# A change to a kernel

A Trainium2 kernel in raw Bass. Each change is traced through the code before it is run; then its result is given, and at the end why.

## The inputs

From the reference program:

~~~python
D_MODEL = 1024
BATCH = 1
SEQ = 1024
DEPTH = 2
N_MIXERS = 3
NORM_EPS = 1e-6
ROPE_THETA = 10000.0
RET_HEADS = 4
RET_QK_DIM = D_MODEL // RET_HEADS
RET_V_DIM = 2 * D_MODEL // RET_HEADS
RET_CHUNK = 128
LRU_WIDTH = -(-(4 * D_MODEL // 3) // 256) * 256
LRU_BLOCKS = 8
LRU_BLOCK_W = LRU_WIDTH // LRU_BLOCKS
LRU_C = 8.0
CONV_WIDTH = 4
SWA_HEAD_DIM = 64
SWA_Q_HEADS = D_MODEL // SWA_HEAD_DIM
SWA_KV_HEADS = 4
SWA_GROUP = SWA_Q_HEADS // SWA_KV_HEADS
SWA_WINDOW = 128
SWA_BLOCK = 128
FFN_HIDDEN = -(-(8 * D_MODEL // 3) // 256) * 256
N_RET = len(range(0, DEPTH, N_MIXERS))
N_LRU = len(range(1, DEPTH, N_MIXERS))
N_SWA = len(range(2, DEPTH, N_MIXERS))
kernel_name = 'hybrid_retention_rglru_swa_sink_decoder'
~~~

The reference program's inputs, by name, type and shape:

~~~text
x: float32 [1, 1024, 1024]
positions: int32 [1, 1024]
mix_norm: float32 [2, 1024]
ffn_norm: float32 [2, 1024]
final_norm: float32 [1024]
ret_w_in: float32 [1, 1024, 6144]
ret_w_out: float32 [1, 2048, 1024]
lru_w_in: float32 [1, 1024, 3072]
lru_conv_w: float32 [1, 4, 1536]
lru_conv_b: float32 [1, 1536]
lru_w_r: float32 [1, 8, 192, 192]
lru_b_r: float32 [1, 8, 192]
lru_w_i: float32 [1, 8, 192, 192]
lru_b_i: float32 [1, 8, 192]
lru_lambda: float32 [1, 1536]
lru_w_out: float32 [1, 1536, 1024]
swa_w_qkv: float32 [0, 1024, 1536]
swa_b_qkv: float32 [0, 1536]
swa_sinks: float32 [0, 16]
swa_w_out: float32 [0, 1024, 1024]
swa_b_out: float32 [0, 1024]
ffn_w_gu: float32 [2, 1024, 5632]
ffn_w_down: float32 [2, 2816, 1024]
~~~

## The kernel

This version passes the check below. Parts that the changes do not touch are left out, as marked.

~~~python
from collections import namedtuple
from contextlib import ExitStack
import concourse.bass as bass
from concourse import mybir
from concourse.alu_op_type import AluOpType as ALU
ACT = mybir.ActivationFunctionType
AX_X = mybir.AxisListType.X
F32 = mybir.dt.float32
F32R = mybir.dt.float32r
I32 = mybir.dt.int32
P = 128
D = 1024
# ... lines 13 to 15 left out
BANK = 512
EPS = 1e-6
HEADS = 4
DK = D // HEADS
DV = 2 * D // HEADS
# ... lines 21 to 30 left out
ITEMS = HEADS * N_CHUNKS
# ... lines 32 to 47 left out
PRODUCTS = 7
F_UNITS, F_MM, F_EV, F_SUMS = 2 * PRODUCTS + 4, 2 * PRODUCTS + 18, 10 + 16, 8
TILES = 4
G_UP = TILES * PRODUCTS
# ... lines 52 to 66 left out
IN_UNITS = 24
OUT_UNITS = 64
PROJECTED = 7 * IN_UNITS
RETENTION = Counts(PROJECTED, PROJECTED, 5 * IN_UNITS, 4 * IN_UNITS, IN_UNITS, 0, 0, 0, 0, 0, IN_UNITS // 2,
                   IN_UNITS // 2)
OUT = RETENTION.after(Counts(OUT_UNITS, OUT_UNITS, 0, 0, 0, 0, 0, 0, 0, 0, OUT_UNITS // 8, OUT_UNITS // 8))
NOTHING = Counts(*[0] * 12)
def counts(pairs, fours):
    return Counts(*(o + p * pairs + f * fours for o, p, f in zip(OUT, OF_PAIR, OF_FOUR)))
RET = -1
FIRST = {RET: NOTHING, 0: counts(0, 0), 1: counts(1, GROUPS_OF_4[0])}
IN_ORDER = ([(kind, h, i) for h, kinds in ((0, "v"), (1, "v"), (0, "qk"), (1, "qk"), (2, "vqk"), (3, "vqk"))
             for kind in kinds for i in ((0, 1) if kind == "v" else (0,))]
            + [("g", h, i) for h in range(HEADS) for i in range(2)])
def in_no(kind, h, i=0):
    return IN_ORDER.index((kind, h, i))
def turned_no(r):
    return sum(IN_ORDER[i][0] in "qk" for i in range(r))
def plain_no(r):
    return r - turned_no(r)
def gate_no(r):
    return r - HEADS * 4
def in_ev(r, e):
    return (EV_FIRST.index((r, e)) if r < 2 else 5 * r + e) + 1
ITEM_PARTS = 4
FIRST_PART = 47
PARTS = {}
for m in range(ITEM_PARTS * ITEMS):
    PARTS.setdefault(FIRST_PART + m * 16 // 9, []).append((m // ITEM_PARTS, m % ITEM_PARTS))
# ... lines 96 to 103 stand in the diff
END_1 = counts(4, sum(GROUPS_OF_4))
def four(layer, g):
    return counts(1 + layer, layer * GROUPS_OF_4[0] + g)
def x_done(nh, s):
    return 5 * TILES + 4 * ((D_A12, D_S4), (D_A22, D_S3))[s // 4][nh] + s % 4 + 1
E_T5, E_T7, E_T6, E_C21, E_C12 = range(5)
UNIT_EV = tuple(range(14)) + (14, 22, 23, 31)
PLACES = [(u, p) for u in range(TILES) for p in range(PRODUCTS)]
PLACES_FIRST = [(u, p) for p in (0, 4, 1, 2, 3) for u in range(2)] + [(u, p) for u in range(2) for p in (5, 6)]
AT = {up: i for i, up in enumerate(PLACES)}
AT_FIRST = {up: i for i, up in enumerate(PLACES_FIRST)}
EV_FIRST = [(0, E_T5), (1, E_T5), (0, E_T7), (0, E_T6), (0, E_C21), (1, E_T7), (1, E_T6), (0, E_C12), (1, E_C21),
            (1, E_C12)]
SUMS_FIRST = [(0, 1), (0, 2), (0, 3), (1, 1), (1, 2), (1, 3), (0, 6), (1, 6)]
FOUR = range(4)
HN_ACT = ([(w, k) for k in FOUR for w in ("Q11h", "q11")] + [(w, k) for k in FOUR for w in ("Q21h", "q21")]
          + [("T1h", 0), ("q12", 0), ("q12", 1), ("T1h", 1), ("T1h", 2), ("q12", 2), ("T1h", 3), ("q12", 3)]
          + [("T3h", k) for k in FOUR] + [("Q22h", k) for k in (0, 1, 3, 2)] + [("T2h", k) for k in FOUR]
          + [("T4h", k) for k in FOUR])
HN_DVE = ([("Q11l", k) for k in FOUR] + [("Q21l", k) for k in FOUR]
          + [("T1", k) for k in FOUR] + [("T1l", 0), ("T1l", 1), ("T3", 0), ("T1l", 2), ("T1l", 3)]
          + [("T3", k) for k in (1, 2, 3)] + [("T2", k) for k in (0, 1, 3, 2)] + [("Q22l", 0)] + [("T3l", k) for k in FOUR]
          + [("Q22l", 1), ("Q22l", 3)] + [("T2l", k) for k in FOUR] + [("Q22l", 2)]
# ... lines 127 to 139 left out
class Tally:
# ... lines 141 to 144 left out
    def end(self, turns):
# ... lines 146 to 154 left out
def build(nc, x, positions, mix_norm, ffn_norm, final_norm, ret_w_in, ret_w_out, lru_w_in, lru_conv_w,
# ... lines 156 to 158 left out
    with ctx:
# ... lines 160 to 226 left out
        o_dram = nc.dram_tensor("attended", (4 * HEADS, P, S), F32, kind="Internal").ap()
# ... lines 228 to 242 left out
        def row_form(h, k, i):
            c = slice(k * 512 + i * P, k * 512 + (i + 1) * P)
            return rows_hi[h][:, c], rows_lo[h][:, c]
        def out_ring(w):
            return wo[w % RING][0][:], wo[w % RING][1][:]
        def bank(e, a=0, n=BANK):
            return ps[:, (e % 8) * BANK + a:(e % 8) * BANK + a + n]
# ... lines 250 to 351 left out
        f_mm, f_ev, f_t, f_sig = sem("f_mm"), sem("f_ev"), sem("f_t"), sem("f_sig")
# ... lines 353 to 368 left out
        def _(sp):
            def x_blocks(first, end):
                for s in range(first, end):
# ... lines 372 to 386 left out
            def in_rows(r):
                kind, h, i = IN_ORDER[r]
                a = {"q": h * DK, "k": D + h * DK, "v": 2 * D + h * DV + i * 2 * P,
                     "g": 2 * D + HEADS * DV + h * DV + i * 2 * P}[kind]
# ... lines 391 to 439 left out
                spilled(r + 1)
                if it:
                    sp.wait_ge(r_ot, 2 * it)
                sp.dma_start(v_raw[:].rearrange("p (d n) -> p d n", d=4),
                             tokens(in_dram[2 * r:2 * r + 4], 4, c * ITEM, ITEM)).then_inc(r_vin, 16)
            def store_o(it):
                h, c = divmod(it, N_CHUNKS)
                sp.wait_ge(r_oc, 2 * it + 2)
                sp.dma_start(tokens(o_dram[4 * h:4 * h + 4], 4, c * ITEM, ITEM),
                             o_raw[:].rearrange("p (d n) -> p d n", d=4)).then_inc(r_ost, 16)
            def load_rows(q):
                half, h = divmod(q, HEADS)
                if q >= 3:
                    sp.wait_ge(r_rl, q - 1 if q > 4 else q - 2)
                else:
                    sp.wait_ge(r_ot, 2 * ITEMS)
                    sp.wait_ge(r_rope, 12 * 2 * HEADS)
                    sp.wait_ge(r_o, 2 * ITEMS)
                sp.wait_ge(r_ost, 16 * N_CHUNKS * (h + 1))
                r = in_no("g", h)
                spilled(r)
                spilled(r + 1)
                for src, dst in zip((o_dram[4 * h:4 * h + 4], in_dram[2 * r:2 * r + 4]), o_and_g(q)):
# ... lines 463 to 469 stand in the diff
                    sp.wait_ge(f_wready, PROJECTED + w - 8 + 1)
                f_load(w % 8, ret_w_out[0][k * P:(k + 1) * P, nh * 512:(nh + 1) * 512])
            def x_again(half):
                for s in range(4 * half, 4 * half + 4):
                    sp.dma_start(X[:, s * D:(s + 1) * D], x[0, s * P:(s + 1) * P, :]).then_inc(x_back[half], 16)
            def retention():
                x_blocks(0, 4)
                rows_0, rows_1 = in_rows(0), in_rows(1)
                for i in (0, 3):
                    f_load(i, rows_0[i])
                    f_load(4 + i, rows_1[i])
                x_blocks(4, SB)
                for i in (1, 2):
                    f_load(i, rows_0[i])
                for i in (1, 2):
                    f_load(4 + i, rows_1[i])
                sp.dma_start(pos[:], positions.to_broadcast([P, S])).then_inc(pos_in, 16)
                sp.dma_start(invf[:], inv_freq).then_inc(pos_in, 16)
                sp.dma_start(mask[:], causal[:, 0:SCORE_N]).then_inc(mask_in, 16)
                sp.dma_start(gam[:].rearrange("p (h n) -> p h n", h=HEADS), decay.rearrange("h p n -> p h n"))\
                  .then_inc(decay_in, 16)
                in_weights(2, 12)
                in_weights(3, 14)
                spill(0)
                spill(1)
                for r in range(2, IN_UNITS):
                    for p in range(PRODUCTS):
                        if p == 2 and r > 2:
                            spill(r - 1)
                        if r == 6 and p == 2:
                            load_v(0)
                            load_qk(0)
                        if p == 5 and r + 2 < IN_UNITS:
                            in_weights(r + 2, PRODUCTS * (r + 1))
                        for it, part in PARTS.get(PRODUCTS * r + p, ()):
                            if part == 1 and it + 1 < ITEMS:
                                load_qk(it + 1)
                            if part == 3:
                                if it + 1 < ITEMS:
                                    load_v(it + 1)
                                store_o(it)
                        if r == IN_UNITS - 2 and p == 6:
                            load_rows(0)
                            load_rows(1)
                            load_rows(2)
                        if r == IN_UNITS - 1 and p == 3:
                            for w in range(4):
                                out_weight(w)
                for w in range(4, 8):
                    out_weight(w)
# ... lines 520 to 531 stand in the diff
            retention()
            def ffn(layer):
                def tile_rows_of(f, u):
                    return [rows(ffn_w_gu[layer], kh, up * FFN + (f + u) * P)
                            for up, kh in ((0, 0), (1, 0), (1, 1), (0, 1))]
                def down_rows(f, nh):
                    return ffn_w_down[layer][f * P:(f + 1) * P, nh * 512:(nh + 1) * 512]
                def tile_ahead(n, f, after_four):
                    for i, src in enumerate(tile_rows_of(f, 0)):
                        if after_four:
                            sp.wait_ge(f_wready, n.units - 2 * PRODUCTS + 2 * D_S3 + 2)
                        else:
                            sp.wait_ge(f_wready, n.units - F_UNITS + 2 * PRODUCTS + i + 1)
                        f_load(i, src)
                def pair(n, f, first=False, last=False):
                    if first:
                        for i, src in enumerate(tile_rows_of(f, 0)):
                            if layer == 0:
                                sp.wait_ge(f_wready, n.units - 8 + i + 1)
                            f_load(i, src)
                    else:
                        tile_ahead(n, f, not last)
                    for i, src in enumerate(tile_rows_of(f, 1)):
# ... lines 555 to 619 left out
            sp.wait_ge(f_mm, LAST_FOUR.mm + G_UP)
# ... lines 621 to 634 left out
            sp.wait_ge(f_mm, LAST.mm + AT[1, 0] + 1)
# ... lines 636 to 650 left out
        def _(pool):
# ... lines 652 to 856 left out
            def out_lower(w):
                hi, lo_ = out_ring(w)
                pool.wait_ge(f_whi, PROJECTED + w + 1)
# ... lines 860 to 866 left out
            pool.wait_ge(f_mm, LAST_FOUR.mm + G_UP)
# ... lines 868 to 900 left out
        def _(pe):
            def free(e):
                pe.wait_ge(psum_free, e - 7)
            def three(o, l_hi, l_lo, r_hi, r_lo, start, stop, begins=False, onto=False):
                m = nc.tensor.matmul(o, l_hi, r_hi, start=start, stop=False, skip_group_check=onto)
                if begins:
                    m.then_inc(w_begun, 1)
                nc.tensor.matmul(o, l_hi, r_lo, start=False, stop=False, skip_group_check=onto)
                return nc.tensor.matmul(o, l_lo, r_hi, start=False, stop=stop, skip_group_check=onto)
            def rows_unit(j, u, kh, banks):
                pe.wait_ge(w_ready, u + 1)
                for kk in range(4):
                    w = slice((j % RING) * 512 + kk * P, (j % RING) * 512 + (kk + 1) * P)
                    for hf in range(2):
                        r = slice((kh * 4 + kk) * S + hf * 512, (kh * 4 + kk) * S + (hf + 1) * 512)
                        m = three(bank(banks[hf]), w_hi[:, w], w_lo[:, w], h_hi[:, r], h_lo[:, r],
# ... lines 917 to 919 left out
            def cols_unit(j, u, k, nk, l_hi, l_lo, at, e0, base, ready=None):
                pe.wait_ge(w_ready, u + 1)
                w = slice((j % RING) * 512, (j % RING + 1) * 512)
                for s in range(SB):
# ... lines 924 to 928 left out
                    m = three(bank(e0 + s), l_hi[:, c:c + P], l_lo[:, c:c + P], w_hi[:, w], w_lo[:, w],
# ... lines 930 to 936 left out
            def out_by_halves(n, nk, u0, at, ready, between):
                for half in range(2):
                    for nh in range(2):
                        for k in range(nk):
# ... lines 941 to 943 left out
                            w_h, w_l = out_unit(j)
                            for i in range(4):
# ... lines 946 to 951 left out
                                m = three(bank(b), *at(half * 4 + i, k), w_h, w_l,
# ... lines 953 to 956 left out
            def norm_and_tile(u0, banks):
# ... lines 958 to 974 left out
                def products(i):
# ... lines 976 to 984 left out
                    m = three(bank(banks[hf]), w_hi[:, w], w_lo[:, w], h_hi[:, r], h_lo[:, r],
# ... lines 986 to 1042 left out
            def product(n, u, p, at=AT, there=lambda k: None):
                j, form = at[u, p], H_OF[p]
                w_h, w_l = f_unit(j)
                pe.wait_ge(f_wready, n.units + j + 1)
                for k in range(4):
                    there(k)
                    w, r = slice(k * P, (k + 1) * P), h_cut(form, k)
                    m = three(f_bank(u, p), w_h[:, w], w_l[:, w], H_hi[:, r], H_lo[:, r],
                              p < 4 and k == 0, k == 3, onto=p >= 4)
                m.then_inc(f_mm, 1)
# ... lines 1053 to 1114 left out
            def ffn(layer):
# ... lines 1116 to 1124 left out
                def down(n, nh, k, s, w, added=None, first=False):
# ... lines 1126 to 1132 left out
                    w_h, w_l = f_unit(2 * PRODUCTS + (2 * nh + k if w is None else 2 * k + nh), w is not None)
                    return three(ps[:, b * BANK:(b + 1) * BANK], fa_hi[:, at:at + P], fa_lo[:, at:at + P],
                                 w_h, w_l, k == 0, k == CT - 1)
# ... lines 1136 to 1144 left out
                def down_product(n, p):
                    for j in range(2):
                        w_h, w_l = f_unit(G_UP + 2 * p + j)
                        pe.wait_ge(f_wready, n.units + G_UP + 2 * p + j + 1)
                        pe.wait_ge(f_ready, n.rdy + (2 * p + j + 1 if p < 2 else D_RDY[p]))
                        for i in range(4):
# ... lines 1151 to 1155 left out
                            m = three(ps[:, b * BANK:(b + 1) * BANK], fa_hi[:, at:at + P], fa_lo[:, at:at + P],
                                      w_h, w_l, j == 0 and D_ONTO[p] is None, j == 1, onto=D_ONTO[p] is not None)
                            if j or i == 3:
                                m.then_inc(f_mm, 1)
                def pair(n, first=False, last=False):
# ... lines 1161 to 1166 left out
                    if last:
                        for k in range(CT):
                            pe.wait_ge(f_wready, n.units + 2 * PRODUCTS + 2 * k + 2)
                            for s in range(4):
                                acted(n, k, s)
                                for nh in range(2):
                                    m = down(n, nh, k, s, True)
                                    if k == CT - 1:
                                        m.then_inc(f_mm, 1)
                        for s in range(4, SB):
                            for nh in range(2):
# ... lines 1178 to 1180 left out
                                m.then_inc(f_mm, 1)
                        return
                    for nh in range(2):
                        for k in range(CT):
                            pe.wait_ge(f_wready, n.units + 2 * PRODUCTS + 2 * nh + k + 1)
                            for s in range(SB):
# ... lines 1187 to 1189 left out
                                if k or s == SB - 1:
                                    m.then_inc(f_mm, 1)
# ... lines 1192 to 1201 left out
            def in_product(r, p):
# ... lines 1203 to 1214 left out
                w_h, w_l = f_unit(j)
                pe.wait_ge(f_wready, j + 1)
                for k in range(4):
                    w, h = slice(k * P, (k + 1) * P), h_cut(form, k)
                    m = three(in_bank(r, p), w_h[:, w], w_l[:, w], H_hi[:, h], H_lo[:, h],
                              p < 4 and k == 0, k == 3, onto=p >= 4)
                m.then_inc(f_mm, 1)
            def keys_and_scores(it):
# ... lines 1223 to 1229 left out
                if c < N_CHUNKS - 1:
                    for d in range(2):
                        for blk in range(CHUNK):
                            at = d * ITEM + blk * P
                            m = nc.tensor.transpose(bank(4, (d * CHUNK + blk) * P, P), k_raw[:, at:at + P], ident[:])
                    m.then_inc(r_keys, 1)
                at = 0
                for blk, n in SCORES:
                    for d in range(2):
                        k_h, k_l = item_rows((ik_hi, ik_lo), d, blk)
                        q = slice(d * ITEM + blk * P, d * ITEM + blk * P + n)
                        m = three(bank(5, at, n), k_h, k_l, iq_hi[:, q], iq_lo[:, q], d == 0, d == 1)
                    at += n
                m.then_inc(r_scored, 1)
            def values_turned(it):
# ... lines 1245 to 1249 left out
                for blk in range(CHUNK):
                    for d in range(4):
                        m = nc.tensor.transpose(bank(4 + blk, d * P, P),
                                                v_raw[:, d * ITEM + blk * P:d * ITEM + (blk + 1) * P], ident[:])
                    m.then_inc(r_vt, 1)
            def outputs_and_state(it):
# ... lines 1256 to 1260 left out
                for blk in range(CHUNK):
                    o = bank(4 + blk)
                    for key in range(blk + 1):
                        a = KEYS_AT[key] + (blk - key) * P
                        m = three(o, sc_hi[:, a:a + P], sc_lo[:, a:a + P], half_of(iv_hi, key), half_of(iv_lo, key),
                                  key == 0, c == 0 and key == blk)
                    if c:
                        for d in range(2):
                            m = three(o, *item_rows((iq_hi, iq_lo), d, blk), half_of(st_hi, d), half_of(st_lo, d),
                                      False, d == 1)
                    m.then_inc(r_o, 1)
                if c == N_CHUNKS - 1:
                    return
                for d in range(2):
                    for blk in range(CHUNK):
                        m = three(bank(6 + d), *item_rows((kt_hi, kt_lo), d, blk), half_of(iv_hi, blk),
                                  half_of(iv_lo, blk), c == 0 and blk == 0, blk == CHUNK - 1, onto=c > 0)
                    m.then_inc(r_s, 1)
            def outputs_turned(it):
                for blk in range(CHUNK):
                    pe.wait_ge(r_on, 2 * it + blk + 1)
                    for d in range(4):
                        m = nc.tensor.transpose(bank(4 + blk, d * P, P),
                                                o_part[:, blk * 512 + d * P:blk * 512 + (d + 1) * P], ident[:])
                    m.then_inc(r_ot, 1)
# ... lines 1286 to 1292 stand in the diff
                        pe.wait_ge(r_rl, half * HEADS + h + 1)
                    for i in range(4):
                        if w == 0:
                            if i == 0:
# ... lines 1297 to 1314 stand in the diff
            pe.wait_ge(ident_ready, 2)
            pe.wait_ge(vec_in, 16 * 7)
            nc.tensor.transpose(ps[:, 0:P], vec[:], ident[:]).then_inc(vec_T, 1)
            for i in range(7):
                transposes(RET, i)
            pe.wait_ge(cols_ready, 1)
            first_products(RET)
            for r in range(2, IN_UNITS):
                for p in range(PRODUCTS):
                    in_product(r, p)
                    for it, part in PARTS.get(PRODUCTS * r + p, ()):
                        if part == 0:
                            keys_and_scores(it)
                        elif part == 1:
                            values_turned(it)
                        elif part == 2:
                            outputs_and_state(it)
                        else:
                            outputs_turned(it)
            out_rows()
            ffn(0)
            def lru_into(u0, base, e0, first=False):
                for tile in range(GT):
# ... lines 1338 to 1342 left out
            def lru_gates(g, base, e0, u_hi, u_lo):
                pe.wait_ge(wri_ready, 2 * g + 2)
                for hf in range(2):
# ... lines 1346 to 1351 left out
                    def meets(tile, kt, start, stop):
                        for m_i in range(2):
# ... lines 1354 to 1356 left out
                            m = three(bank(e), *operands(tile, m_i, kt), start, stop)
                            if stop:
                                m.then_inc(psum_full, 1)
                    def halves_meet():
                        for m_i in range(2):
                            a_w, a_wl, a_u, a_ul = operands(0, m_i, 1, slice(0, 64))
                            b_w, b_wl, b_u, b_ul = operands(2, m_i, 1, slice(64, P))
                            a, b = bank(event(0, m_i)), bank(event(2, m_i))
# ... lines 1365 to 1399 left out
            for first, n in ((0, 4), (4, 2), (6, 2)):
                for k in range(GT):
# ... lines 1402 to 1405 left out
                    for s in range(first, first + n):
# ... lines 1407 to 1410 left out
                        m = three(bank(e), a_hi[:, c:c + P], a_lo[:, c:c + P], w_hi[:, w], w_lo[:, w],
# ... lines 1412 to 1431 left out
        def _(act):
# ... lines 1433 to 1441 left out
            def root(first, end, turn):
                act.wait_ge(n_var, turn)
                nc.scalar.activation(rstd[:, first:end], ssq[:, first:end],
# ... lines 1445 to 1524 left out
            def multiplied(n, j):
                act.wait_ge(f_mm, n.mm + UNIT_EV[j - 3] + 1)
            def first_term(n, u, at=AT):
                act.wait_ge(f_mm, n.mm + at[u, 0] + 1)
                nc.scalar.activation(r3(u % 2), f_bank(u, 0), ACT.Copy).then_inc(f_t, 1)
            def silu_1(n, u, at=AT):
                act.wait_ge(f_mm, n.mm + at[u, 4] + 1)
# ... lines 1532 to 1548 left out
            def norm_by_halves_act(layer, ahead=lambda w: None):
# ... lines 1550 to 1552 left out
                (_, _, turn_a), (_, _, turn_b) = norm_turns(0 if layer == RET else n)
# ... lines 1554 to 1564 left out
                def unit(j):
                    act.wait_ge(f_mm, c.mm + j - 3 + 1)
# ... lines 1567 to 1603 left out
                        upper(H_Q11, k)
                    plain(0)
                    plain(1)
                    for k in (0, 1, 2):
                        upper(H_Q21, 4 + k)
                    plain(2)
                    plain(3)
                    upper(H_Q21, 7)
                    first_term(c, 0, AT_FIRST)
                    for s in (6, 7):
                        act.wait_ge(x_in[s], 16)
                        square_rows(s, 0, t_b[:, t_cut(s - 4)])
                    for k in FOUR:
                        plain(4 + k)
                    unit(3)
                    first_term(c, 1, AT_FIRST)
                    scaled_last()
                    act.wait_ge(n_sq, SB)
                    from_sum(H_T1, 0, t_a, "T1")
                    q_12(0)
                    q_12(1)
                    from_sum(H_T1, 1, t_a, "T1")
                else:
# ... lines 1627 to 1633 stand in the diff
                            added(act, n, half, s)
# ... lines 1635 to 1641 stand in the diff
                    ahead(48)
                    for k in FOUR:
                        from_bank(H_hi[:, h_cut(H_Q11, k)], k)
                        if k == 0:
                            act.wait_ge(n_sq, sq + 8)
                        from_bank(t_q[:, t_cut(k)], k)
                        ahead(49 + k)
                    for s in range(4, SB):
                        added(act, n, 0, s)
                        square_rows(s, 0, r3(s))
                    ahead(55)
                    for k in FOUR:
                        from_bank(H_hi[:, h_cut(H_Q21, k)], 4 + k)
                        if k == 0:
                            act.wait_ge(n_sq, sq + 12)
                        from_bank(r3(4 + k), 4 + k)
                        ahead(56 + k)
                    ahead(OUT_UNITS)
                    if layer == 0:
                        for j in range(3):
                            w_round_first(c, j)
                    for s in range(4, SB):
                        added(act, n, 1, s)
# ... lines 1665 to 1694 left out
                for u in range(2):
                    if layer == RET:
                        act.wait_ge(f_mm, AT_FIRST[u, 4] + 1)
# ... lines 1698 to 1703 left out
            def in_first_term(r):
                act.wait_ge(f_mm, PRODUCTS * r + 1)
                act.wait_ge(r_spill[r % 2], 64 * (r // 2))
                nc.scalar.activation(r3(r % 2), in_bank(r, 0), ACT.Copy).then_inc(f_t, 1)
            def in_first_quarter(r):
                act.wait_ge(f_mm, PRODUCTS * r + 5)
# ... lines 1710 to 1725 left out
            def item_keys(it):
                if it % N_CHUNKS < N_CHUNKS - 1:
                    act.wait_ge(r_keys, chunks_before(it) + 1)
                    nc.scalar.activation(kt_hi[:], bank(4), ACT.Copy).then_inc(r_kth, 1)
# ... lines 1730 to 1734 left out
            def item_values(it):
                act.wait_ge(decay_in, 16)
                for blk in range(CHUNK):
                    act.wait_ge(r_vt, 2 * it + blk + 1)
                    nc.scalar.activation(half_of(iv_hi, blk), bank(4 + blk), ACT.Copy, scale=decayed(it, blk, 0))\
                        .then_inc(r_vh, 1)
            def item_squares(it):
                act.wait_ge(r_ost, 16 * it)
                for blk in range(CHUNK):
                    act.wait_ge(r_o, 2 * it + blk + 1)
                    nc.scalar.activation(o_raw[:, blk * 512:(blk + 1) * 512], bank(4 + blk), ACT.Square,
                                         scale=decayed(it, blk, 1), accum_out=ssq[:, blk:blk + 1]).then_inc(r_osq, 1)
                act.wait_ge(r_osq, 2 * it + 2)
                nc.scalar.activation(rstd[:, 0:CHUNK], ssq[:, 0:CHUNK], ACT.Sqrt, bias=eps, scale=1.0 / DV)\
                    .then_inc(r_root, 1)
                if it % N_CHUNKS < N_CHUNKS - 1:
                    for d in range(2):
                        act.wait_ge(r_s, 2 * chunks_before(it) + d + 1)
                        nc.scalar.activation(half_of(st_hi, d), bank(6 + d), ACT.Copy).then_inc(r_sth, 1)
            def item_turned(it):
                for blk in range(CHUNK):
                    act.wait_ge(r_ot, 2 * it + blk + 1)
                    nc.scalar.activation(o_raw[:].rearrange("p (d n) -> p d n", d=4)[:, :, blk * P:(blk + 1) * P],
                                         bank(4 + blk).rearrange("p (d n) -> p d n", d=4), ACT.Copy).then_inc(r_oc, 1)
# ... lines 1759 to 1765 stand in the diff
                    act.wait_ge(r_ot, 2 * ITEMS)
                    act.wait_ge(r_rope, 12 * 2 * HEADS)
                elif w == 1:
                    act.wait_ge(r_ost, 16 * ITEMS)
                elif w == 2:
                    act.wait_ge(f_mm, PROJECTED - 1)
                else:
                    act.wait_ge(f_mm, PROJECTED + w - 2)
                act.wait_ge(f_in[w % 8], 16 * (IN_UNITS // 2 + w // 8 + 1))
                nc.scalar.activation(out_ring(w)[0], f_in_raw(w % 8), ACT.Copy).then_inc(f_whi, 1)
            def projected():
                for j in range(11, 17):
                    act.wait_ge(f_mm, j - 2)
                    if j < 14:
                        w_round_first(NOTHING, j)
                    else:
                        tile_round(NOTHING, j)
                for r in range(2, IN_UNITS):
                    kind = IN_ORDER[r][0]
                    for p in range(PRODUCTS):
                        j = PRODUCTS * r + p
                        if p == 0:
                            in_first_term(r)
                        if j + 3 < PROJECTED:
                            act.wait_ge(f_mm, j + 1)
# ... lines 1791 to 1822 left out
            def out_ahead(end, done=[3]):
                for w in range(done[0], end):
                    if w in ROWS_AT:
                        rows_upper(ROWS_AT[w])
                    out_round(w)
                done[0] = max(done[0], end)
# ... lines 1829 to 1849 left out
            def ffn(layer):
                def pair(n, last=False):
                    def ahead(j):
                        if last and 2 * PRODUCTS <= j < F_UNITS:
                            if j >= 2 * PRODUCTS + CT:
                                multiplied(n, j - CT)
                            w_round(n, j, True)
                        elif j < F_UNITS:
                            multiplied(n, j)
                            w_round(n, j)
                        elif not last:
                            multiplied(n, j)
                            w_round(n, j)
                    act.wait_ge(f_mm, n.mm)
                    w_round(n, 2)
                    first_term(n, 0)
                    ahead(3)
                    ahead(4)
                    ahead(5)
                    ahead(6)
                    silu_1(n, 0)
                    ahead(7)
                    ahead(8)
                    ahead(9)
# ... lines 1874 to 1876 left out
                    ahead(10)
                    act_round(n, 0, 1)
                    for j in (11, 12, 13):
                        ahead(j)
                    silu_1(n, 1)
                    ahead(14)
                    ahead(15)
                    if last:
                        ahead(16)
                        ahead(17)
# ... lines 1887 to 1889 left out
                    for j in (18, 19) if last else (16, 17, 18, 19):
                        ahead(j)
                def group(n, last=False):
                    def used(j):
                        if j < G_UP:
                            act.wait_ge(f_mm, n.mm + j + 1)
                        else:
                            act.wait_ge(f_mm, d_mm(n, (j - G_UP) // 2, (j - G_UP) % 2))
                    def ahead(j):
                        if last and j >= G_UNITS:
                            return
                        used(j - 3)
                        if j < G_UP:
                            tile_round(n, j)
                        elif j < G_UNITS:
                            down_round(n, (j - G_UP) // 2, (j - G_UP) % 2)
                        else:
                            tile_round(n.after(OF_FOUR), j - G_UNITS)
# ... lines 1908 to 1911 left out
                    def upper_both(form):
                        act.wait_ge(f_mm, d_mm(n, form - 2, 1))
# ... lines 1914 to 1918 left out
                    act.wait_ge(f_mm, n.mm)
                    tile_round(n, 2)
                    for u in range(TILES):
                        b = PRODUCTS * u
                        first_term(n, u)
                        for j in range(3, 7):
                            ahead(b + j)
                        silu_1(n, u)
                        for j in range(7, 10):
                            ahead(b + j)
                        upper(D_A12 if u >= 2 else D_A11, u % 2)
                        silu_2(n, u)
                    for form in (D_S2, D_S1, D_S3, D_A22, D_S4):
                        ahead(G_UP + 2 * form - 1)
                        ahead(G_UP + 2 * form)
                        upper_both(form)
                    for j in range(G_UNITS - 1, G_UNITS + 2):
                        ahead(j)
# ... lines 1937 to 1969 left out
            def gate_chain(g, base, e0, y_hi, early=0):
                def gates(i):
                    tile = GATE_TILES[i % GT]
                    full(base + e0 + 2 * i)
                    nc.scalar.activation(r_buf[i], bank(e0 + 2 * i), ACT.Sigmoid,
# ... lines 1975 to 1978 left out
                    nc.scalar.activation(i_buf[i % 3], bank(e0 + 2 * i + 1), ACT.Sigmoid,
# ... lines 1980 to 2034 left out
            for s, _, turn in norm_turns(4):
# ... lines 2036 to 2049 left out
        def _(dve):
# ... lines 2051 to 2057 left out
            def inverse_root(n, first, end, turn):
                if n == 0:
                    dve.wait_ge(n_sq_dve, end)
                dve.wait_ge(n_sq, end if n == 0 else 16 * n - 8 + (2 * end if n % 2 else 12 if first else 16))
                TT(ssq[:, first:end], ssq[:, first:end], ssq[:, 8 + first:8 + end], ALU.add).then_inc(n_var, 1)
                dve.wait_ge(n_root, turn)
                nc.vector.reciprocal(rstd[:, first:end], rstd[:, first:end]).then_inc(n_rstd, 1)
# ... lines 2065 to 2128 left out
            def add(e, le, s, nh):
                c = slice(s * D + nh * 512, s * D + (nh + 1) * 512)
                full(e)
                TT(X[:, c], bank(le), X[:, c], ALU.add).then_inc(psum_free, 1)
            def norm_by_halves(layer):
                g0 = C_MIX if layer == RET else C_FFN + layer * 8
                fulls, n = 16 * (layer + 1), 0 if layer == RET else 2 * layer + 1
                (_, _, turn_a), (_, _, turn_b) = norm_turns(n)
# ... lines 2137 to 2145 left out
                def adds(half, nh):
                    for i in range(4):
                        e = by_halves(n, nh, half * 4 + i)
                        if layer == 0:
                            out_add(half, nh, i)
# ... lines 2151 to 2232 left out
                plain(H_Q22, 0, 12, "Q22h")
                for k in FOUR:
                    lower(H_T3, k, t_b, "T3h")
                plain(H_Q22, 1, 13, "Q22h")
                plain(H_Q22, 3, 15, "Q22h")
                for k in FOUR:
                    lower(H_T2, k, t_a, "T2h")
                plain(H_Q22, 2, 14, "Q22h")
                t_4(0)
                t_4(1)
                for k in FOUR:
                    dve.wait_ge(hn_dve, hn_at(HN_DVE, "T4", k, layer))
                    lower(H_T4, k, t_a, "T4h")
                    if k == 0:
                        first_sum(layer, 0, E_T5)
                    if k < 2:
                        t_4(k + 2)
            def first_sum(layer, u, e):
                n, p = FIRST[layer], {E_T5: 1, E_T7: 2, E_T6: 3}[e]
                dve.wait_ge(f_mm, n.mm + AT_FIRST[u, p] + 1)
                if e == E_T5:
                    dve.wait_ge(f_t, n.t + u + 1)
                else:
# ... lines 2256 to 2262 stand in the diff
                else:
                    dve.wait_ge(psum_full, 8 * half + 4 * nh + i + 1)
                at = (4 * half + i) * D + nh * 512
                TT(X[:, at:at + 512], bank(i + (4 if w == 31 else 0)), X[:, at:at + 512], ALU.add).then_inc(psum_free, 1)
            def in_sum(r, e):
                p = (1, 2, 3)[e]
                t = r3(r % 2)
                dve.wait_ge(f_mm, PRODUCTS * r + p + 1)
                if e:
                    dve.wait_ge(f_ev, in_ev(r, e - 1))
                else:
                    dve.wait_ge(f_t, r + 1)
                TT(t, in_bank(r, p), t, ALU.add).then_inc(f_ev, 1)
            def in_less(r, e, mm):
                c = in_parts(r)[1 if e == E_C21 else 2]
                dve.wait_ge(f_mm, mm)
                dve.wait_ge(f_ev, in_ev(r, E_T6))
                if r >= 2:
                    dve.wait_ge(r_spill[(r - 1) % 2], 64 * ((r - 1) // 2 + 1))
                TT(c, r3(r % 2), in_bank(r, 1 if e == E_C21 else 2), ALU.subtract).then_inc(f_ev, 1)
            def first_pair_up():
                def less_(u, e):
                    in_less(u, e, AT_FIRST[u, 5 if e == E_C21 else 6] + 1)
# ... lines 2286 to 2294 left out
            def turned(r, first, end):
# ... lines 2296 to 2300 left out
                def one(n, out, a, b, op, needs=0):
                    if first < n <= end:
# ... lines 2303 to 2305 left out
                if first == 0:
# ... lines 2307 to 2309 left out
                    dve.wait_ge(f_mm, PRODUCTS * r + 5)
# ... lines 2311 to 2331 left out
            def item_keys(it):
                dve.wait_ge(mask_in, 16)
                dve.wait_ge(r_scored, it + 1)
                TT(score[:], bank(5, 0, SCORE_N), mask[:], ALU.mult).then_inc(r_mask, 1)
                if it % N_CHUNKS < N_CHUNKS - 1:
                    dve.wait_ge(r_kth, chunks_before(it) + 1)
                    TT(kt_lo[:], bank(4), kt_hi[:].bitcast(F32), ALU.subtract).then_inc(r_kt, 1)
# ... lines 2339 to 2343 left out
            def item_values(it):
                for blk in range(CHUNK):
                    dve.wait_ge(r_vh, 2 * it + blk + 1)
                    STT(half_of(iv_lo, blk), bank(4 + blk), decayed(it, blk, 0), half_of(iv_hi, blk).bitcast(F32),
                        ALU.mult, ALU.subtract).then_inc(r_v, 1)
            def item_outputs(it):
# ... lines 2350 to 2352 left out
                for blk in range(CHUNK):
                    TS(half_of(o_part, blk), bank(4 + blk), decayed(it, blk, 1), rstd[:, blk:blk + 1],
                       ALU.mult, ALU.mult).then_inc(r_on, 1)
                if it % N_CHUNKS < N_CHUNKS - 1:
                    for d in range(2):
                        n = 2 * chunks_before(it) + d + 1
                        dve.wait_ge(r_sth, n)
                        TT(half_of(st_lo, d), bank(6 + d), half_of(st_hi, d).bitcast(F32), ALU.subtract)\
                            .then_inc(r_st, 1)
            def rows_gated(q):
                o, g = o_and_g(q)
                dve.wait_ge(r_rin[ROWS_IN[q]], 32 * ROWS_IN[:q + 1].count(ROWS_IN[q]))
                TT(o, o, g, ALU.mult).then_inc(r_gated, 1)
            def rows_lower(q):
                dve.wait_ge(r_rh, q + 1)
                TT(rows_lo[q % HEADS][:], o_and_g(q)[0], rows_hi[q % HEADS][:].bitcast(F32), ALU.subtract)\
                    .then_inc(r_rl, 1)
            def projected():
                first_pair_up()
                for r in range(2, IN_UNITS):
                    turn = IN_ORDER[r][0] in "qk"
                    for p in range(PRODUCTS):
# ... lines 2375 to 2382 left out
                                turned(r, 2, 6)
                        elif p == 6:
                            in_less(r, E_C12, j + 1)
                        turn_arguments(r, p)
                        if j == FIRST_PART - 1:
                            item_lower(0)
                        for it, part in PARTS.get(j, ()):
                            if part == 0:
                                item_keys(it)
                            elif part == 1:
                                item_values(it)
                            elif part == 2:
                                item_outputs(it)
                            elif it + 1 < ITEMS:
                                item_lower(it + 1)
                        if p == 6 and turn:
                            turned(r, 6, 9)
                        if p == 0 and IN_ORDER[r - 1][0] in "qk":
                            turned(r - 1, 9, 12)
                        if r == IN_UNITS - 1:
                            if p in (2, 3):
                                rows_gated(p - 2)
                            elif p == 5:
                                rows_lower(0)
                rows_lower(1)
            def out_rows():
                for q in (2, 3):
                    rows_gated(q)
                    rows_lower(q)
                for i in range(4):
                    out_add(0, 0, i)
                for q in (4, 5, 6):
                    rows_gated(q)
                    rows_lower(q)
                for i in range(4):
                    out_add(0, 1, i)
                rows_gated(7)
                rows_lower(7)
            def first_tiles_up(layer):
                n = FIRST[layer]
                def multiplied(u, p):
                    dve.wait_ge(f_mm, n.mm + AT_FIRST[u, p] + 1)
                def up_1(u):
                    multiplied(u, 5)
                    dve.wait_ge(f_ev, ev_at(n, u, E_T6, True))
                    if u:
                        dve.wait_ge(f_act, n.act + 1)
                    TT(r3(6), r3(u), f_bank(u, 1), ALU.subtract).then_inc(f_ev, 1)
                def act_1(u):
                    dve.wait_ge(f_ev, ev_at(n, u, E_C21, True))
                    dve.wait_ge(f_sig, n.sig + u + 1)
                    TT(r3(2 + u), r3(2 + u), r3(6), ALU.mult).then_inc(f_act, 1)
                def gate_2(u):
                    multiplied(u, 6)
                    TT(r3(7), r3(u), f_bank(u, 2), ALU.subtract).then_inc(f_ev, 1)
                def act_2(u):
                    dve.wait_ge(f_sig, n.sig + 2 + u + 1)
                    TT(r3(4 + u), r3(4 + u), r3(u), ALU.mult).then_inc(f_act, 1)
                def split(u, half):
                    at = u * S + half * 512
                    dve.wait_ge(f_rounded, n.rnd + 2 * u + half + 1)
                    TT(fa_lo[:, at:at + 512], r3((2, 4)[half] + u), fa_hi[:, at:at + 512].bitcast(F32), ALU.subtract)\
# ... lines 2445 to 2462 left out
            def ffn(layer):
                def tile(n, u, split, behind=lambda: None):
                    evs = n.ev + 5 * u
                    def multiplied(p):
                        dve.wait_ge(f_mm, n.mm + AT[u, p] + 1)
# ... lines 2468 to 2491 left out
                def pair(n, first=False, last=False, between=lambda: None):
# ... lines 2493 to 2500 left out
                    for nh in range(2):
                        for s in range(SB):
                            dve.wait_ge(f_mm, n.mm + 2 * PRODUCTS + nh * 9 + s + 2)
                            f_add(s, nh, s)
                def group(n, amid=lambda: None):
# ... lines 2506 to 2529 left out
                    def adds(p):
                        hf, nh = D_TO[p]
                        for i in range(4):
                            dve.wait_ge(f_mm, d_mm(n, p, 1, i))
# ... lines 2534 to 2689 left out
            step.end(GROUPS - 1)
# ... lines 2691 to 2713 left out
            for s in range(SB):
                for nh in range(2):
                    dve.wait_ge(f_mm, LAST.mm + 2 * PRODUCTS + 2 * s + nh + 1)
# ... lines 2717 to 2723 left out
def constants():
    import numpy as np
    freq = np.float32(10000.0) ** (-np.arange(P, dtype=np.float32) * np.float32(2.0) / np.float32(DK))
    log_gamma = np.log1p(-(2.0 ** (-5.0 - np.arange(HEADS, dtype=np.float64))))
# ... lines 2728 to 2748 left out
~~~

## The check

Each version is built for the chip and then run in the instruction-level simulator with its race detector on. The run must end, and the outputs must be finite and agree with the reference within bounds. A version can fail by a data race, a semaphore race, a deadlock, NaN or inf, wrong values, a read of memory that it has not written, or a refusal by the build. The simulator fills memory that was never written with NaN and refuses most reads of bytes that still belong to an earlier tile.

## Change 1, to the kernel above

~~~diff
--- before.py
+++ after.py
@@ -96,8 +96,10 @@
 def chunks_before(it):
     return it // N_CHUNKS * (N_CHUNKS - 1) + it % N_CHUNKS
 TURNS = {44: range(4), 51: range(4, 8)}
+def out_place(w):
+    return (0, w // 4 % 2, w // 8, w % 4) if w < 32 else (1, w // 16 % 2, w // 4 % HEADS, w % 4)
 ROWS_IN = (0, 1, 2, 0, 1, 0, 1, 0)
-ROWS_AT = {5: 2, 9: 3, 22: 4, 26: 5, 30: 6, 35: 7}
+ROWS_AT = {8: 2, 14: 3, 20: 4, 24: 5, 28: 6, 35: 7}
 END_0 = counts(1, GROUPS_OF_4[0])
 LAST_FOUR = counts(1, GROUPS_OF_4[0] - 1)
 NEXT_TO_LAST, LAST = counts(2, sum(GROUPS_OF_4)), counts(3, sum(GROUPS_OF_4))
@@ -463,7 +465,8 @@
                     sp.dma_start(dst.rearrange("p (d n) -> p d n", d=4), tokens(src, 4, half * 512, 512))\
                       .then_inc(r_rin[ROWS_IN[q]], 16)
             def out_weight(w):
-                nh, k = w // 16 % 2, w % 16
+                _, nh, h, k = out_place(w)
+                k += 4 * h
                 if w < 8:
                     sp.wait_ge(f_wready, PROJECTED - (0 if w >= 4 else PRODUCTS))
                 else:
@@ -520,12 +523,12 @@
                 spill(IN_UNITS - 1)
                 load_rows(3)
                 for w in range(8, OUT_UNITS):
-                    if w in (10, 18, 32, 36):
-                        load_rows({10: 4, 18: 5, 32: 6, 36: 7}[w])
-                    if w == 14:
+                    if w in (18, 24, 30, 33):
+                        load_rows({18: 4, 24: 5, 30: 6, 33: 7}[w])
+                    if w == 18:
                         sp.wait_ge(r_rl, 3)
                         x_again(0)
-                    if w == 42:
+                    if w == 38:
                         sp.wait_ge(r_rl, 7)
                         x_again(1)
                     out_weight(w)
@@ -1286,7 +1289,8 @@
             def out_rows():
                 last = IN_UNITS - 1
                 for w in range(OUT_UNITS):
-                    half, nh, h, k = w // 32, w // 16 % 2, w // 4 % HEADS, w % 4
+                    half, nh, h, k = out_place(w)
+                    first, end = h + k == 0, (h, k) == (HEADS - 1, 3)
                     w_h, w_l = out_ring(w)
                     pe.wait_ge(f_wready, PROJECTED + w + 1)
                     if nh == 0 and k == 0:
@@ -1297,18 +1301,18 @@
                                 pe.wait_ge(r_c11, plain_no(last) + 1)
                             else:
                                 pe.wait_ge(f_ev, in_ev(last, (None, E_C21, E_C12, E_T6)[i]))
-                        elif w == 16:
+                        elif w == 4:
                             if i < 2:
                                 pe.wait_ge(r_oc, 2 * ITEMS)
                             else:
                                 pe.wait_ge(r_st, 2 * (N_CHUNKS - 1) * HEADS)
-                        elif w % 16 == 0:
+                        elif first:
                             pe.wait_ge(psum_free, (w - 32) // 2 + i + 1)
-                        m = three(bank(i + (4 if w // 16 == 1 else 0)), *row_form(h, k, i), w_h, w_l,
-                                  w % 16 == 0, w % 16 == 15)
+                        m = three(bank(i + (4 if nh > half else 0)), *row_form(h, k, i), w_h, w_l,
+                                  first, end)
                         if i == 3:
                             m.then_inc(f_mm, 1)
-                        elif w % 16 == 15:
+                        elif end:
                             m.then_inc(psum_full, 2 if i == 2 else 1)
                     for i in TURNS.get(w, ()):
                         transposes(0, i)
@@ -1627,7 +1631,7 @@
                     if layer == 1:
                         for j in range(3):
                             w_round_first(c, j)
-                    ahead(20)
+                    ahead(31)
                     load_sqrt()
                     for half in range(2):
                         for s in range(4):
@@ -1635,7 +1639,7 @@
                             if half:
                                 act.wait_ge(n_sq, sq + s + 1)
                             square_rows(s, half, junk(s))
-                            ahead(22 + 2 * s if half == 0 else 37 + s)
+                            ahead(32 + s if half == 0 else 37 + s)
                         ahead(36)
                     ahead(41)
                     root(0, 4, turn_a)
@@ -1759,7 +1763,7 @@
             def rows_upper(q):
                 half, h = divmod(q, HEADS)
                 act.wait_ge(r_gated, q + 1)
-                act.wait_ge(f_mm, PROJECTED + 20 + 4 * h if half else PROJECTED - (0 if h >= 2 else 4))
+                act.wait_ge(f_mm, PROJECTED + 8 * h + 8 if half else PROJECTED - (0 if h >= 2 else 4))
                 nc.scalar.activation(rows_hi[h][:], o_and_g(q)[0], ACT.Copy).then_inc(r_rh, 1)
             def out_round(w):
                 if w == 0:
@@ -2256,7 +2260,7 @@
                     dve.wait_ge(f_ev, ev_at(n, u, E_T5 if e == E_T7 else E_T7, True))
                 TT(r3(u), f_bank(u, p), r3(u), ALU.add).then_inc(f_ev, 1)
             def out_add(half, nh, i):
-                w = 32 * half + 16 * nh + 15
+                w = ((27, 31), (47, 63))[half][nh]
                 dve.wait_ge(x_back[half], 64)
                 if i == 3:
                     dve.wait_ge(f_mm, PROJECTED + w + 1)
~~~

### Trace

1. The diff, hunk by hunk:
 - `out_place(w)` is new. For w < 32 it gives half 0, nh = w//4%2, h = w//8, k = w%4; otherwise half 1, nh = w//16%2, h = w//4%4.
 - `ROWS_AT` moves q2..q6 to w = 8, 14, 20, 24, 28; q7 stays at 35.
 - `out_weight` takes nh and row block 4h+k from `out_place`.
 - The SP loop moves `load_rows(4..7)` to w = 18, 24, 30, 33, `x_again(0)` to 18 and `x_again(1)` to 38.
 - PE `out_rows` gets new indices, `first`/`end` flags, the bank 4-7 waits at w = 4, and bank choice `nh > half`.
 - ACT: `ahead(20)` becomes `ahead(31)`, and `ahead(22 + 2 * s` becomes `ahead(32 + s`.
 - `rows_upper` waits for `f_mm` at PROJECTED + 8h + 8 in half 1.
 - `out_add` takes w from ((27, 31), (47, 63)).

2. Coverage of `out_place`. w 0-3 is (nh0, h0), 4-7 (nh1, h0), 8-11 (nh0, h1), 24-27 (nh0, h3), 28-31 (nh1, h3). w 32-47 is nh0 and 48-63 is nh1, each with h 0..3. Every (half, nh, h, k) appears once. `out_weight(13)` gives nh 1, h 1, k 1, so row block 5 and columns 512-1023. PE at w = 13 uses `row_form(1, 1, i)` with ring slot 13 % RING, which is the matching block.

3. PSUM groups. Half 0 nh0 fills banks 0-3 and nh1 fills banks 4-7, open together. `start` is true at w = 0 and w = 4, `stop` at w = 27 and w = 31. The Trainium skill's PSUM page says `first_mm` clears bits only in the bank it writes, so four-bank sets that are disjoint do not clear each other. In half 1, `nh > half` is never true, so banks 0-3 serve both groups, with starts at 32 and 48. No group loses its partial sum.

4. Are banks 4-7 free at w = 4? i 0 and 1 wait `r_oc` at 2*ITEMS, the ACT copies out of banks 4 and 5 from the last `outputs_turned`. i 2 and 3 wait `r_st` at 2*(N_CHUNKS-1)*HEADS, the last subtract out of banks 6 and 7. The same conditions used to stand at w = 16, and none of their producers depends on an output unit. The earlier position is covered.

5. Bank reuse in half 1. At w = 32 the wait is `psum_free` >= i+1, the add of (0, 0, i). At w = 48 it is 8+i+1, after eight half-0 adds and then (1, 0, i). The counts match the order of the adds.

6. Row buffers. Does `rows_upper(4)` overwrite `rows_hi[0]` while it is still read? Head h is last read in half 0 at w = 8h+7. `f_mm` rises once per w at i == 3, so PROJECTED + 8h + 8 means exactly that w = 8h+7 is done. `rows_lower` follows through `r_rh`. PE waits for `r_rl` at w = 0, 8, 16, 24 (values 1..4) and 32, 36, 40, 44 (5..8), always before the first use of that head. That overwrite is guarded.

7. `out_add` targets. The nh0 group of half 0 ends at w = 27. For i < 3 the wait is `psum_full` and for i == 3 it is `f_mm` >= PROJECTED + 28. The value is right for the data. It is also twelve units later than the former PROJECTED + 16, so the queues that sit behind this wait need tracing.

8. DVE order. Its `out_rows` has no hunk. It runs `rows_gated`/`rows_lower` for q 2 and 3, then `for i in range(4): out_add(0, 0, i)`, and only then `for q in (4, 5, 6)`. Thus `r_gated` reaches 4 (q 0..3) and its fifth increment comes after `out_add(0, 0, 3)`, whose wait is `f_mm` >= PROJECTED + 28.

9. ACT order. `out_ahead` walks w from 3 and runs `rows_upper(ROWS_AT[w])` before `out_round(w)`. `ahead(31)` covers w = 3..30 before any square of X. First trips: `out_round(3)` waits `f_mm` >= PROJECTED + 1, which is w = 0 done. At w = 8 `rows_upper(2)` waits `r_gated` >= 3, which arrives from q 2. At w = 14 `rows_upper(3)` waits for 4, which arrives from q 3, since `load_rows(3)` is issued before SP's w = 8 with `r_rl` >= 1. At w = 20 `rows_upper(4)` waits `r_gated` >= 5.

10. Can `r_gated` reach 5? It needs DVE past `out_add(0, 0, 3)`, so PE must finish w = 27. PE at w = 27 waits `f_wready` >= PROJECTED + 28. Pool's `out_lower(27)` waits `f_whi` >= PROJECTED + 28. `f_whi` rises by one per `out_round`, and ACT has issued rounds only through w = 19, giving PROJECTED + 20. PE therefore runs w = 0..19 and stops at w = 20 on `f_wready` >= PROJECTED + 21. ACT waits for DVE, DVE for PE, PE for Pool, Pool for ACT.

11. Could an omitted line break the cycle? The printed `rows_gated` is where `r_gated` is raised, once per q in printed order, and the i == 3 wait does not depend on the `psum_full` base. The ACT and VectorE queues are strict FIFO in the Trainium skill's PSUM page, so neither can step past its wait. In the earlier code `out_add(0, 0, 3)` needed only w = 15 and `rows_upper(4)` stood before w = 22, so DVE was through its adds before ACT asked for q 4; that slack is now negative, 27 against 20.

12. Remaining places. SP at w = 18 runs `load_rows(4)` (`r_rl` >= 2) and `x_again(0)` (`r_rl` >= 3), both reachable. SP at w = 24 runs `load_rows(5)`, which waits `r_rl` >= 4; q 3's lower part supplies it. SP then stalls at w = 28 on `f_wready` >= PROJECTED + 21, a consequence of the cycle. No race appears among the units that do run.

13. Weighing. Addresses, banks, flags and overwrite guards follow the new order correctly. The certain fault is the unchanged DVE order: adds that need w = 27 stand ahead of the gating that ACT demands before rounding w = 20. It holds on every schedule. The forecast is a hang in the output projection.

Verdict before the run: it deadlocks (chance of passing: 3 in 100).

### Result

The version deadlocked.

~~~text
DeadlockException: Deadlock detected!
simulate(): machine quiescent with 53 timeline(s) still parked — deadlock:
  core 0 I-14347: parked on SemWait { wait: SyncWait { sync_type: semaphore, id: 169, ant_name: Some("r_gated"), wait_mode: sem_ge_imm, wait_value: Some(5), wait_reg: None }, receive_overhead_ns: 4 }
  core 0 I-17644: parked on SemWait { wait: SyncWait { sync_type: semaphore, id: 119, ant_name: Some("psum_full"), wait_mode: sem_ge_imm, wait_value: Some(1), wait_reg: None }, receive_overhead_ns: 7 }
  core 0 I-2122: parked on SemWait { wait: SyncWait { sync_type: semaphore, id: 183, ant_name: Some("f_whi"), wait_mode: sem_ge_imm, wait_value: Some(189), wait_reg: None }, receive_overhead_ns: 35 }
[cut]
~~~

## Trying a fix

Steps 8 to 10 found it: `r_gated` 5 is `rows_upper(4)`, `psum_full` 1 is `out_add(0, 0, 0)`, and `f_whi` 189 = 168 + 21 is `out_lower(20)`; the list is cut. The gating of q 4 to 6 must precede the adds on VectorE.

~~~diff
--- before.py
+++ after.py
@@ -2411,12 +2411,9 @@
                 rows_lower(1)
             def out_rows():
-                for q in (2, 3):
+                for q in (2, 3, 4, 5, 6):
                     rows_gated(q)
                     rows_lower(q)
                 for i in range(4):
                     out_add(0, 0, i)
-                for q in (4, 5, 6):
-                    rows_gated(q)
-                    rows_lower(q)
                 for i in range(4):
                     out_add(0, 1, i)
~~~

ACT asks for q 4, 5 and 6 before w = 20, 24 and 28, now with no add in front. `load_rows(6)` needs only `f_wready` at PROJECTED + 22 and `r_rl` at 5, both within reach. `rows_gated(7)` still follows adds that need w = 31, before ACT's w = 35. The adds keep their order, so the `psum_free` counts hold. The remaining risk is a buffer alias in left-out lines, such as `junk(s)`; a pass is likely. Chance of passing: 85 in 100.

The patched version passed the check.

The pass confirms that the ring is gone and no second fault shows in the simulator; the patched version was not run on a chip. The patch cures the fault. "q 4 to 6 must precede the adds" is too strong: q 6 could stay between the two groups, since ACT asks for it after `out_round(27)`. "needs only" omits `r_ost` and `spilled`; the `junk(s)` remark guesses at left-out lines.

## Why change 1 failed

The rule is that an engine's wait holds back all work queued behind it, so a wait must not need anything which that later work feeds. It comes from the code's waits, together with the Trainium skill's PSUM page: the ScalarE, VectorE and GpSimdE queues are strict FIFO. Before the change the adds in front of q 4 needed w = 15, while q 4 was due before w = 22. A chip would hang on the same semaphore waits (not run).

The trace in hindsight. The forecast was right, and by the real cause. Step 10 decided it, and steps 8 and 9 supplied its two ends. Step 8 quotes the `f_mm` wait of i == 3; VectorE already parks at i == 0 on `psum_full`, and that increment also comes from w = 27, so the ring is the same. Step 11 claims too much of the earlier code: no printed wait puts VectorE through all four adds before ACT asks for q 4. None is needed, since nothing queued behind ACT's wait there feeds w = 15.

The result settles step 11's doubt about omitted lines. The patched version's pass supports steps 2 to 6 on addressing, banks and overwrite guards in the simulator.

To carry over. When a reordering makes a wait need a later unit, recompute that unit, and check whether work queued behind the wait on the same engine is needed to produce it, directly or through an earlier unit.
